# A change to a kernel

A Trainium2 kernel in Tile. Each change is traced through the code before it is run; then its result is given, and at the end why.

## The inputs

From the reference program:

~~~python
D_MODEL = 2048
BATCH = 1
SEQ = 512
DEPTH = 1
DEC_BATCH = 8
DEC_SEQ = 4
PAST_LEN = 1024
PAGE_SIZE = 128
N_BRANCH = 4
BRANCH_W = D_MODEL // N_BRANCH
CHUNK = 128
A_GROUPS = 4
A_GDIM = BRANCH_W // A_GROUPS
CONV_W = 31
H_C = 4
HD = BRANCH_W // H_C
Q_BLOCK = 128
FORGET_BIAS = 3.0
N_MEM = 256
H_M = 4
HD_M = BRANCH_W // H_M
IN_COLS = 12 * BRANCH_W + H_C + N_BRANCH * D_MODEL
ALPHA = (2 * DEPTH) ** 0.25
BETA = (8 * DEPTH) ** -0.25
LN_EPS = 1e-5
kernel_name = 'hybrid_gated_fox_gmlp_conv_step'
_first_inputs = setup_inputs
_narrow_inputs = setup_inputs
~~~

The reference program's inputs, by name, type and shape:

~~~text
x_prompt: float32 [1, 512, 2048]
x_sample: float32 [8, 4, 2048]
mem_prompt: float32 [1, 256, 2048]
cache_k: float32 [1, 80, 128, 4, 128]
cache_v: float32 [1, 80, 128, 4, 128]
cache_logf: float32 [1, 80, 128, 4]
cache_mem_k: float32 [1, 8, 256, 4, 128]
cache_mem_v: float32 [1, 8, 256, 4, 128]
state_conv: float32 [1, 8, 30, 512]
page_table: int32 [8, 8]
w_in: float32 [1, 2048, 14340]
w_mem_k: float32 [1, 2048, 512]
w_mem_v: float32 [1, 2048, 512]
ln_v_g: float32 [1, 512]
ln_v_b: float32 [1, 512]
w_s: float32 [1, 4, 128, 128]
b_s: float32 [1, 4, 128]
w_dw: float32 [1, 31, 512]
b_dw: float32 [1, 512]
ln_c_g: float32 [1, 512]
ln_c_b: float32 [1, 512]
w_pw: float32 [1, 512, 512]
b_pw: float32 [1, 512]
b_f: float32 [1, 4]
w_branch: float32 [1, 4, 512, 2048]
w_out: float32 [1, 2048, 2048]
ln_g: float32 [1, 2048]
ln_b: float32 [1, 2048]
~~~

## The kernel

This version passes the check below. Parts that the changes do not touch are left out, as marked.

~~~python
from contextlib import ExitStack
import concourse.bass as bass
import concourse.tile as tile
from concourse import mybir
from concourse._compat import with_exitstack
F32 = mybir.dt.float32
F32R = mybir.dt.float32r
I32 = mybir.dt.int32
AF = mybir.ActivationFunctionType
ALU = mybir.AluOpType
AX = mybir.AxisListType
D = 2048
BW = 512
KT = D // 128
HALF = 272
NB = 8
NPG = 8
# ... lines 18 to 21 left out
U_A, V_A, G_A, A_B, B_B, G_B, Q_C, K_C, V_C, F_C = [i * BW for i in range(10)]
G_C = F_C + 4
Q_M = G_C + BW
G_M = Q_M + BW
GATE = G_M + BW
class Side:
# ... lines 28 to 36 stand in the diff
        while self.post:
            self.post.pop(0)()
    def _run(self, c):
# ... lines 40 to 43 left out
    def step(self, n):
        n = list(n)
        for i in range(max(n)):
            for c in range(2):
                if i < n[c] and self.q[c] and self._run(c):
                    n[c] = 0
# ... lines 50 to 55 left out
class Piece:
    def __init__(self, **kw):
        self.steps = (2, 1)
        self.after = None
        self.evac = None
        self.__dict__.update(kw)
@with_exitstack
def hybrid_step(ctx: ExitStack, tc: tile.TileContext, I, O):
    nc = tc.nc
    V, S, G, T, SP = nc.vector, nc.scalar, nc.gpsimd, nc.tensor, nc.sync
# ... lines 66 to 78 stand in the diff
        return big.tile(shape, dt, tag="s2", bufs=4, name=nm(n))
    def st(shape, dt=F32, n="st"):
        return big.tile(shape, dt, tag="st", bufs=8, name=nm(n))
    def ps():
        return ps_p.tile([128, 512], F32, tag="ps", name=nm("ps"))
    def accb():
        return acc_p.tile([128, 512], F32, tag="acc", name=nm("acc"))
    def ct(shape, dt=F32, n="c"):
        return const.tile(shape, dt, name=nm(n))
    w_in = I["w_in"][0]
# ... lines 89 to 92 left out
    memp = I["mem_prompt"][0]
    ck = I["cache_k"][0].rearrange("n p h d -> (n p) (h d)")
    cv = I["cache_v"][0].rearrange("n p h d -> (n p) (h d)")
    clf = I["cache_logf"][0].rearrange("n p h -> n (p h)")
    cmk = I["cache_mem_k"][0]
    cmv = I["cache_mem_v"][0]
    side = Side()
    ident = ct([128, 128], n="ident")
    caus = ct([128, 128], n="caus")
    blku = ct([32, 32], n="blku")
# ... lines 103 to 108 stand in the diff
    idx = big.tile([128, 64], I32, tag="ph", bufs=1, name="idx")
    stats = ct([128, 40], n="stats")
    bf8 = ct([8, 1], n="bf8")
    eps = ct([128, 1], n="eps")
    lf = ct([128, 5, 4], n="lf")
    cq = ct([128, 4, 4], n="cq")
    def tri(out, n, sign, op, fill):
        G.affine_select(out=out, in_=out, pattern=[[sign, n]], base=0, channel_multiplier=-sign,
                        compare_op=op, fill=fill)
    def consts_first():
        G.memset(ident, 0.0)
        G.affine_select(out=ident, in_=ident, pattern=[[-1, 128]], base=0, channel_multiplier=1,
                        compare_op=ALU.not_equal, fill=1.0)
    def consts_rest():
        pf = st([128, 1], n="pf")
        G.iota(pf, pattern=[[0, 1]], base=0, channel_multiplier=1, allow_small_or_imprecise_dtypes=True)
        G.dma_start(out=idx, in_=I["page_table"].rearrange("b g -> (b g)").partition_broadcast(128))
        G.memset(eps, EPS)
        V.memset(bf8, 0.0)
        G.dma_start(out=bf8[0:4], in_=I["b_f"].rearrange("o h -> h o"))
# ... lines 129 to 132 left out
        G.affine_select(out=blku, in_=blku, pattern=[[-4, 8], [0, 4]], base=0, channel_multiplier=1,
                        compare_op=ALU.is_ge, fill=0.0)
        V.tensor_copy(out=expd.rearrange("p (h y) -> p h y", h=4), in_=blku.unsqueeze(1).to_broadcast([32, 4, 32]))
        V.tensor_reduce(out=mhead, in_=ident.rearrange("p (h y) -> p h y", h=4), axis=AX.X, op=ALU.add)
        V.memset(ncr.bitcast(F32), 0.0)
        V.tensor_scalar(out=idx, in0=idx, scalar1=128.0, scalar2=pf, op0=ALU.mult, op1=ALU.add)
# ... lines 139 to 142 left out
        for _ in range(6):
# ... lines 144 to 146 left out
        V.tensor_scalar(out=mnew, in0=b[:, 0:32], scalar1=-1.0, scalar2=-NEG, op0=ALU.add, op1=ALU.mult)
        yield
    def t_cconv():
        w = s2([124, 128], n="wdwr")
        G.dma_start(out=w, in_=I["w_dw"][0].rearrange("j (c p) -> (j c) p", p=128))
        c = s2([16, 128], n="cstr")
        for i, k in enumerate(("b_dw", "ln_c_g", "ln_c_b", "b_pw")):
            G.dma_start(out=c[4 * i:4 * i + 4], in_=I[k].rearrange("o (c p) -> (o c) p", p=128))
        for _ in range(4):
            yield
        b = ps()
        T.transpose(b[:, 0:124], w, ident[0:124, 0:124])
        T.transpose(b[:, 128:144], c, ident[0:16, 0:16])
        t = big.tile([128, 140], F32, tag="ph", bufs=1, name="wdwc")
        V.tensor_copy(out=t[:, 0:124], in_=b[:, 0:124])
        V.tensor_copy(out=t[:, 124:140], in_=b[:, 128:144])
        B["wdw"] = t[:, 0:124].rearrange("p (j c) -> p j c", j=31)
        B["cst"] = t[:, 124:140]
        yield
    xhl = [None] * 4
    xraw, xsraw = [None] * 4, [None] * 4
    def x_load(kg):
        a = slot([128, 4, 512], n="xr")
        xraw[kg] = a
# ... lines 171 to 182 stand in the diff
    def split(hi, lo, src):
        S.activation(out=hi, in_=src, func=AF.Copy)
        V.tensor_tensor(out=lo, in0=src, in1=hi.bitcast(F32), op=ALU.subtract)
    def split_later(hi, lo, src, e=V):
        S.activation(out=hi, in_=src, func=AF.Copy)
        side.later(lambda: e.tensor_tensor(out=lo, in0=src, in1=hi.bitcast(F32), op=ALU.subtract))
    def x_make(kg, k):
        a, b = xraw[kg], xsraw[kg]
        if k == 0:
            xhl[kg] = (slot([128, 4, 2, HALF], F32R, n="xh"), slot([128, 4, 2, HALF], F32R, n="xl"))
        h, l = xhl[kg]
        for hf in range(2):
            p = ps()
            for j in range(2):
                T.transpose(p[:, j * 128:(j + 1) * 128], a[:, 2 * hf + j, k * 128:(k + 1) * 128], ident)
            T.transpose(p[:, 256:272], b[:, hf, k * 128:(k + 1) * 128], ident[0:16, 0:16])
# ... lines 199 to 208 stand in the diff
            p.st[c] = [accb() for _ in p.parts]
# ... lines 210 to 225 stand in the diff
            p.later = evac_col(p, 0)
    def evac_col(p, c):
        return [p.fn(c, i, p.st[c][i][:, 0:hi - lo]) for i, (lo, hi) in enumerate(p.parts)]
    def std_evac(p):
        for f in p.later + evac_col(p, 1):
            if f:
# ... lines 232 to 243 stand in the diff
                    if done:
                        done()
                p.evac = ev
            pieces.append(p)
# ... lines 248 to 250 left out
    def add_proj(col, fn, done=None, **kw):
        for m in range(2):
            add_pair(w_in[:, col + m * 256:col + (m + 1) * 256], xmov,
                     lambda c, hf, a, m=m: fn(2 * m + c, hf, a), done if m == 1 else None, **kw)
    def tcols(j):
        return j // 2, (j % 2) * 128
    B = {}
    def blk(n):
        B[n] = slot([128, 4, 2, HALF], n=n)
        return B[n]
    def lazy(n):
        return B[n] if n in B else blk(n)
    tasks = {}
    def ev_qc(c, hf, a):
        S.activation(out=lazy("qc")[:, c, hf, :], in_=a, func=AF.Copy, scale=QS)
    def ev_kc(c, hf, a):
        V.tensor_copy(out=lazy("kc")[:, c, hf, :], in_=a)
    def ev_vc(c, hf, a):
        S.activation(out=lazy("vcT")[:, c, hf, :], in_=a, func=AF.Copy)
    def tok_major(src, j, bank):
        n = 32 if j == 4 else 128
        if j == 4:
            sm = s2([128, 4, 32], n="sm")
            G.tensor_copy(out=sm.rearrange("p c (x y) -> p c x y", x=2), in_=src[:, :, :, 256:272])
        for c in range(4):
            if j == 4:
                i = sm[:, c, :]
            else:
                hf, o = tcols(j)
                i = src[:, c, hf, o:o + 128]
            T.transpose(bank[0:n, c * 128:(c + 1) * 128], i, ident)
# ... lines 282 to 290 left out
    def t_vtok():
        B["vt"] = slot([128, 4, 512], n="vt")
        for j in range(5):
            n = 32 if j == 4 else 128
            b = ps()
            tok_major(B["vcT"], j, b)
            d = vsC if j == 4 else B["vt"][:, j, :]
            V.tensor_copy(out=d, in_=b[0:n])
# ... lines 299 to 308 stand in the diff
        for kt in range(KT):
            for mp in range(2):
                for hf in range(2):
                    T.matmul(out=p.acc[hf][0:8, 0:HALF], lhsT=p.w[:, kt, :],
# ... lines 313 to 322 left out
        V.tensor_copy(out=zs, in_=zf[:, :, 256:272])
# ... lines 324 to 336 left out
        V.tensor_scalar(out=a, in0=z, scalar1=-1.0, scalar2=None, op0=ALU.mult)
        V.tensor_tensor(out=a, in0=a, in1=z, op=ALU.max)
        S.activation(out=e, in_=a, func=AF.Exp, scale=-1.0)
        V.tensor_scalar(out=u, in0=e, scalar1=1.0, scalar2=None, op0=ALU.add)
        S.activation(out=l, in_=u, func=AF.Ln)
        yield
        V.tensor_scalar(out=m, in0=u, scalar1=1.0, scalar2=None, op0=ALU.is_equal)
        V.tensor_scalar(out=a, in0=u, scalar1=-1.0, scalar2=None, op0=ALU.add)
        V.tensor_tensor(out=a, in0=a, in1=m, op=ALU.add)
        V.reciprocal(out=a, in_=a)
        V.tensor_tensor(out=l, in0=l, in1=a, op=ALU.mult)
        V.tensor_tensor(out=l, in0=l, in1=m, op=ALU.add)
        V.tensor_tensor(out=l, in0=l, in1=e, op=ALU.mult)
        V.tensor_scalar(out=z, in0=z, scalar1=0.0, scalar2=None, op0=ALU.min)
        V.tensor_tensor(out=lf, in0=z, in1=l, op=ALU.subtract)
        SP.dma_start(out=O["lfp"].rearrange("(j p) h -> p j h", p=128), in_=lf[:, 0:4, :])
        SP.dma_start(out=O["lfs"], in_=lf[0:32, 4, :])
# ... lines 354 to 359 left out
        lv = lf[:, 0:4, :].rearrange("p j h -> p (j h)")
        T.matmul(out=b[:, 0:16], lhsT=tt[:, 0:128], rhs=lv, start=True, stop=True)
        T.matmul(out=b[:, 16:32], lhsT=tt[:, 128:256], rhs=lv, start=True, stop=True)
        tot = st([128, 4, 4], n="tot")
        V.tensor_copy(out=cq.rearrange("p j h -> p (j h)"), in_=b[:, 0:16])
        V.tensor_copy(out=tot.rearrange("p j h -> p (j h)"), in_=b[:, 16:32])
# ... lines 366 to 374 left out
        V.tensor_scalar(out=nt, in0=b[0:4], scalar1=-1.0, scalar2=None, op0=ALU.mult)
# ... lines 376 to 385 left out
        V.tensor_reduce(out=nmx[:, 0:groups], in_=P, axis=AX.X, op=ALU.max, negate=True)
# ... lines 387 to 393 left out
    def t_attn_c():
        q, k, vt = B["qc"], B["kc"], B["vt"]
        jobs = [(h, qt) for h in range(4) for qt in range(4)]
        Ps, PTs = {}, {}
# ... lines 398 to 416 left out
        def st_t(h, qt):
# ... lines 418 to 422 left out
            PT = s2([128, 512], n="PT")
            S.activation(out=PT[:, 0:n], in_=b[:, 0:n], func=AF.Copy)
            PTs[h, qt] = PT
        def st_v(h, qt):
            hf, o = tcols(qt)
            PT = PTs.pop((h, qt))
# ... lines 429 to 434 left out
        for i in range(n + 2):
# ... lines 436 to 440 left out
            if 0 <= i - 1 < n:
                st_t(*jobs[i - 1])
                yield
# ... lines 444 to 572 stand in the diff
                T.transpose(b[:, pg * 128:(pg + 1) * 128], L[:, o:o + 128], ident)
            for pg in range(pc):
                d = PT[:, kc * pc + pg, :, 0:16].rearrange("p b (h t) -> p b h t", h=4)
                i = b[:, pg * 128:(pg + 1) * 128].rearrange("p (h b t) -> p b h t", h=4, b=8)
                if pg % 2:
                    V.tensor_copy(out=d, in_=i)
                else:
                    S.activation(out=d, in_=i, func=AF.Copy)
# ... lines 581 to 587 stand in the diff
        def final(g, Oa):
            b = ps()
# ... lines 590 to 597 left out
        for i, (g, pg) in enumerate(vo):
            if pg == 0:
                ob = ps()
            vr = vl.pop(i)
# ... lines 602 to 682 stand in the diff
            mem["k"] = [s2([128, 512], n="mk") for _ in range(2)]
            for j in range(2):
                S.activation(out=mem["k"][j], in_=mem["a", 0, j], func=AF.Copy)
                SP.dma_start(out=O["mkp"][j * 128:(j + 1) * 128], in_=mem["k"][j])
# ... lines 687 to 698 left out
    def t_attn_m():
        q, mkv = B["qm"], B["mkv"]
        jobs = [(h, hf) for h in range(4) for hf in range(2)]
        Ps, PTs = {}, {}
# ... lines 703 to 740 left out
    def ev_gate(n, br, wait=()):
        tmp = {}
        def fn(c, hf, a):
            if br not in B:
                side.finish(*[tasks[t] for t in wait])
                B[br] = (slot([128, 4, 2, HALF], F32R, n="bh"), slot([128, 4, 2, HALF], F32R, n="bl"))
            if c % 2 == 0 and hf == 0:
                tmp[0] = kt_t([128, 2, 2, HALF], n="sg")
            sg = tmp[0][:, c % 2, hf, :]
            S.activation(out=sg, in_=a, func=AF.Sigmoid)
            V.tensor_tensor(out=sg, in0=a, in1=sg, op=ALU.mult)
            def rest():
                V.tensor_tensor(out=sg, in0=sg, in1=B[n][:, c, hf, :], op=ALU.mult)
                split(B[br][0][:, c, hf, :], B[br][1][:, c, hf, :], sg)
            return rest
        return fn
    hacc = [None] * 4
    def add_gates(i, br, first, afters=None):
        for m in range(8):
            sgs = {}
            def ev_sig(c, hf, a, sgs=sgs):
                if not sgs:
                    sgs[0] = kt_t([128, 2, 2, HALF], n="gs")
                S.activation(out=sgs[0][:, c, hf, :], in_=a, func=AF.Sigmoid)
            def ev_prod(c, hf, a, sgs=sgs, m=m):
                mt = 2 * m + c
                if hacc[mt // 4] is None:
                    hacc[mt // 4] = slot([128, 4, 2, HALF], n="h")
                hd = hacc[mt // 4][:, mt % 4, hf, :]
                s = sgs[0][:, c, hf, :]
                if first:
                    V.tensor_tensor(out=hd, in0=a, in1=s, op=ALU.mult)
                else:
                    V.tensor_tensor(out=s, in0=a, in1=s, op=ALU.mult)
                    G.tensor_tensor(out=hd, in0=hd, in1=s, op=ALU.add)
            col = GATE + i * D + m * 256
            add_pair(w_in[:, col:col + 256], xmov, ev_sig, after=afters if m == 7 else None)
            add_pair(w_branch[i, :, m * 256:(m + 1) * 256], [lambda: flat(B[br])], ev_prod)
    def ev_va(c, hf, a):
        S.activation(out=lazy("va")[:, c, hf, :], in_=a, func=AF.Gelu_apprx_tanh)
    def ev_ua(c, hf, a):
        S.activation(out=lazy("ua")[:, c, hf, :], in_=a, func=AF.Gelu_apprx_tanh)
    def t_a():
# ... lines 784 to 786 left out
        lng, lnb = cA[:, 1024:1536], cA[:, 1536:2048]
        wsS = cA[0:32, 2048:2176].rearrange("p (g b t) -> p g b t", g=4, b=8)
# ... lines 789 to 800 stand in the diff
        for j in range(5):
            n = 32 if j == 4 else 128
            b = ps()
            tok_major(B["va"], j, b)
            V.bn_stats(out=stt[0:n, j], in_=b[0:n])
# ... lines 806 to 811 stand in the diff
        yield
        for j in (4, 0, 1, 2, 3):
            n = 32 if j == 4 else 128
            d = vs if j == 4 else vt[:, j]
# ... lines 816 to 825 left out
        V.tensor_copy(out=wsT, in_=b)
        yield
        rep = s2([128, 32], n="rep")
        V.tensor_copy(out=rep.rearrange("p (b t) -> p b t", b=8), in_=ident[:, 0:4].unsqueeze(1).to_broadcast([128, 8, 4]))
        b = ps()
        T.matmul(out=b[0:32, 0:512], lhsT=rep, rhs=wsT, start=True, stop=True)
        w4 = s2([32, 4, 4], n="w4")
        V.tensor_copy(out=w4, in_=b[0:32, 0:512].rearrange("p (g t) -> p g t", g=4)[:, :, 0:4])
# ... lines 834 to 855 left out
        V.tensor_tensor(out=t, in0=b[:, 0:128].rearrange("p (g b t) -> p g b t", g=4, b=8),
                        in1=bsb[:, :, 0:4].unsqueeze(2).to_broadcast([128, 4, 8, 4]), op=ALU.add)
        uv = u[:, :, :, 256:272]
        V.tensor_tensor(out=uv, in0=t.rearrange("p g (x b) t -> p g x (b t)", x=2), in1=uv, op=ALU.mult)
        yield
    def ev_ab(c, hf, a):
        S.activation(out=lazy("ab")[:, c, hf, :], in_=a, func=AF.Copy)
# ... lines 863 to 868 left out
        S.activation(out=sg, in_=a, func=AF.Sigmoid)
        ab = B["ab"][:, c, hf, :]
        V.tensor_tensor(out=B["hb"][:, c, 30 + hf * 256:30 + (hf + 1) * 256], in0=ab[:, 0:256], in1=sg[:, 0:256],
                        op=ALU.mult)
        V.tensor_tensor(out=B["hs"][:, c, 4 * hf:4 * hf + 4, 30:34],
                        in0=ab[:, 256:272].rearrange("p (b t) -> p b t", b=4),
                        in1=sg[:, 256:272].rearrange("p (b t) -> p b t", b=4), op=ALU.mult)
    def t_b():
        hb, hs = B["hb"], B["hs"]
        wdw, cst = B["wdw"], B["cst"]
# ... lines 879 to 897 left out
        S.activation(out=o, in_=b[0:30], func=AF.Copy)
        SP.dma_start(out=O["cvp"], in_=o)
# ... lines 900 to 975 left out
        S.activation(out=sg, in_=a, func=AF.Sigmoid)
        V.tensor_tensor(out=lazy("gb")[:, c, hf, :], in0=a, in1=sg, op=ALU.mult)
# ... lines 978 to 981 left out
        V.scalar_tensor_tensor(out=o, in0=a, scalar=B["cst"][:, 12 + c:13 + c], in1=B["gb"][:, c, hf, :], op0=ALU.add,
                               op1=ALU.mult)
# ... lines 984 to 994 left out
    def fin_x(g, j):
        def go():
            t = fin["x", g, j] = slot([128, D], n="xa")
            if j == 2:
                SP.dma_start(out=t[0:32], in_=xs)
            else:
                SP.dma_start(out=t, in_=xp[(2 * g + j) * 128:(2 * g + j + 1) * 128])
            if "st" not in fin:
                fin["st"] = slot([128, 3, 8, 6], n="fst")
        return go
    def fin_p(k):
        def go():
            fin[k] = slot([128, D], n=k)
            SP.dma_start(out=fin[k], in_=I[k][0].partition_broadcast(128))
        return go
# ... lines 1010 to 1032 left out
    def t_ln(g):
# ... lines 1034 to 1051 left out
        for j in js:
            n, mv, r = par[j]
            x = fin["x", g, j]
            for q in range(4):
# ... lines 1056 to 1067 left out
                else:
                    SP.dma_start(out=d, in_=xq)
                for _ in range(4 - g):
                    yield 1
# ... lines 1072 to 1111 stand in the diff
        add_pair(I["w_pw"][0][:, m * 256:(m + 1) * 256], [lambda: flat(B["yhl"])],
                 lambda c, hf, a, m=m: ev_pw(2 * m + c, hf, a))
    add_gates(1, "brB", False, [h_split(0), h_split(1), h_split(2), None])
    marks["out"] = len(pieces)
# ... lines 1116 to 1133 stand in the diff
        for i, p in enumerate(pieces):
            p.i = i
        nload, nconv = 0, 0
        def load():
            nonlocal nload
            pieces[nload].load(pieces[nload])
            nload += 1
        def conv():
# ... lines 1142 to 1169 stand in the diff
                mm_k(pieces[i], pieces[i].mov(), c, k)
            side.flush()
            if j == 11:
# ... lines 1173 to 1187 stand in the diff
                p.after()
        pieces[-1].evac()
        side.finish(*side.q[0])
        side.finish(*[g for q in side.q for g in list(q)])
# ... lines 1192 to 1198 left out
def kernel(**inputs):
# ... lines 1200 to 1210 left out
    for i, shape in enumerate(_OUTS):
        outs.append(nc.dram_tensor(f"out_{i}_dram", shape, _mybir.dt.float32, kind="ExternalOutput").ap())
# ... lines 1213 to 1231 left out
~~~

## The check

Each version is built for the chip and then run in the instruction-level simulator with its race detector on. The run must end, and the outputs must be finite and agree with the reference within bounds. A version can fail by a data race, a semaphore race, a deadlock, NaN or inf, wrong values, a read of memory that it has not written, or a refusal by the build. The simulator fills memory that was never written with NaN and refuses most reads of bytes that still belong to an earlier tile. Tile gives a tile its slot at its first write; tiles of one tag take their slots in the order in which the code first writes them, while other ready work may be reordered; a deadlock over slots is found when the kernel is built. The race detector takes semaphore waits and drains, with what follows from them, as order. Queue order serves between TensorE's matmuls and transposes, except in the row-tile case below; on another engine it does not order a compute instruction's write after an earlier compute instruction's read, whatever the distance. It also counts as data races, when nothing orders them, two engines on one PSUM bank and 32-partition quadrant, reads included; two matmuls from different row tiles of one tiling mode into one bank and quadrant; and two Pool instructions in which different Q7 cores both read or both write the same 16 partitions, the cores being counted from each operand's start partition. A wait on an engine's compute instruction covers its earlier compute instructions. Most reads of SBUF or PSUM bytes last written under another tensor's name are refused, padding included.

## Change 1, to the kernel above

~~~diff
--- before.py
+++ after.py
@@ -28,9 +28,14 @@
     def __init__(self):
         self.q = ([], [])
         self.post = []
+        self.vec = None
     def add(self, gen, chain):
         self.q[chain].append(gen)
         return gen
+    def vector(self, n):
+        for _ in range(n):
+            if self.vec and next(self.vec, self) is self:
+                self.vec = None
     def later(self, f):
         self.post.append(f)
     def flush(self):
@@ -66,13 +71,14 @@
     const = ctx.enter_context(tc.tile_pool(name="const", bufs=1))
     big = ctx.enter_context(tc.tile_pool(name="big", bufs=1))
     acc_p = ctx.enter_context(tc.tile_pool(name="acc", bufs=4, space=bass.MemoryType.PSUM))
+    dram = ctx.enter_context(tc.tile_pool(name="dram", bufs=1, space=bass.MemoryType.DRAM))
     ps_p = ctx.enter_context(tc.tile_pool(name="ps", bufs=4, space=bass.MemoryType.PSUM))
     cnt = [0]
     def nm(p):
         cnt[0] += 1
         return f"{p}{cnt[0]}"
     def slot(shape, dt=F32, n="slot"):
-        return big.tile(shape, dt, tag="slot", bufs=17, name=nm(n))
+        return big.tile(shape, dt, tag="slot", bufs=18, name=nm(n))
     def kt_t(shape, dt=F32, n="kt"):
         return big.tile(shape, dt, tag="kt", bufs=3, name=nm(n))
     def s2(shape, dt=F32, n="s2"):
@@ -103,6 +109,7 @@
     expd = ct([32, 128], n="expd")
     mnew = ct([128, 32], n="mnew")
     mhead = ct([128, 4], n="mhead")
+    cqr = ct([128, 1], n="cqr")
     vsC = ct([64, 512], n="vsC")[32:64]
     ncr = ct([128, 256], F32R, n="ncr")
     nsel = ct([128, 2, 4], F32R, n="nsel")
@@ -171,12 +178,12 @@
         if kg:
             SP.dma_start(out=a, in_=xp[:, kg * 512:(kg + 1) * 512].rearrange("(j p) c -> p j c", p=128))
             return
-        p = pieces[0]
-        p.raw = big.tile([128, 4, 256], F32, tag="raw", bufs=3, name=nm("raw"))
+        for p in pieces[0:2]:
+            p.raw = big.tile([128, 2, 256], F32, tag="raw", bufs=5, name=nm("raw"))
         for k in range(4):
             SP.dma_start(out=a[:, :, k * 128:(k + 1) * 128],
                          in_=xp[:, k * 128:(k + 1) * 128].rearrange("(j p) c -> p j c", p=128))
-            SP.dma_start(out=p.raw[:, k], in_=p.src[k * 128:(k + 1) * 128])
+            SP.dma_start(out=pieces[k // 2].raw[:, k % 2], in_=w_in[k * 128:(k + 1) * 128, Q_C:Q_C + 256])
     def xs_load(kg):
         xsraw[kg] = kt_t([16, 2, 512], n="xsr")
         SP.dma_start(out=xsraw[kg], in_=xs[:, kg * 512:(kg + 1) * 512].rearrange("(j p) c -> p j c", p=16))
@@ -199,10 +206,10 @@
             split(h[:, k, hf, :], l[:, k, hf, :], p[:, 0:HALF])
     pieces = []
     def std_load(p):
-        p.raw = big.tile([128, 4, 256], F32, tag="raw", bufs=3, name=nm("raw"))
+        p.raw = big.tile([128, 2, 256], F32, tag="raw", bufs=5, name=nm("raw"))
         SP.dma_start(out=p.raw, in_=p.src.rearrange("(k p) c -> p k c", p=128))
     def std_conv(p):
-        p.w = big.tile([128, 2, 4, 256], F32R, tag="whl", bufs=3, name=nm("whl"))
+        p.w = big.tile([128, 2, 2, 256], F32R, tag="whl", bufs=4, name=nm("whl"))
         split_later(p.w[:, 0], p.w[:, 1], p.raw, G if marks["dw"] <= p.i < marks["pw"] else V)
     def mm_k(p, mv, c, k):
         if p.first and k == 0:
@@ -210,16 +217,17 @@
         for wp, mp in ((0, 0), (0, 1), (1, 0)):
             for i, (lo, hi) in enumerate(p.parts):
                 T.matmul(out=p.st[c][i][:, 0:hi - lo], lhsT=p.w[:, wp, k, c * 128:(c + 1) * 128],
-                         rhs=mv[mp][:, k, lo:hi], start=p.first and k == 0 and wp == 0 and mp == 0,
-                         stop=p.last and k == 3 and wp == 1)
+                         rhs=mv[mp][:, p.k0 + k, lo:hi], start=p.first and k == 0 and wp == 0 and mp == 0,
+                         stop=p.last and k == 1 and wp == 1)
     def std_mm(p):
         mv = p.mov()
+        n = p.steps
+        if marks["dw"] <= p.i < marks["pw"] and pieces[p.i - 1].last:
+            n = (n[0], 0)
+        side.step(n)
+        side.vector(rate(p.i))
         for c in range(2):
-            n = p.steps
-            if c == 0 and marks["dw"] <= p.i < marks["pw"] and pieces[p.i - 1].last:
-                n = (n[0], 0)
-            side.step(n)
-            for k in range(4):
+            for k in range(2):
                 mm_k(p, mv, c, k)
             side.flush()
         if p.last:
@@ -232,12 +240,12 @@
                 f()
     def add_pair(src, movs, fn, done=None, parts=((0, HALF), (HALF, 2 * HALF)), steps=(2, 1), after=None):
         s = {}
-        n = len(movs)
+        n = 2 * len(movs)
         for g in range(n):
-            p = Piece(src=src[g * 512:(g + 1) * 512], mov=movs[g], first=g == 0, last=g == n - 1, st=s, fn=fn,
-                      load=std_load, conv=std_conv, mm=std_mm, parts=parts, steps=steps)
-            if after:
-                p.after = after[g]
+            p = Piece(src=src[g * 256:(g + 1) * 256], mov=movs[g // 2], k0=2 * (g % 2), first=g == 0, last=g == n - 1,
+                      st=s, fn=fn, load=std_load, conv=std_conv, mm=std_mm, parts=parts, steps=steps)
+            if after and g % 2:
+                p.after = after[g // 2]
             if p.last:
                 def ev(p=p):
                     std_evac(p)
@@ -299,10 +307,10 @@
             SP.dma_start(out=O["vs"] if j == 4 else O["vp"][j * 128:(j + 1) * 128], in_=d)
             yield
     def f_load(p):
-        p.raw = big.tile([128, 16, 4], F32, tag="raw", bufs=3, name=nm("raw"))
+        p.raw = big.tile([128, 16, 4], F32, tag="raw", bufs=5, name=nm("raw"))
         SP.dma_start(out=p.raw, in_=w_in[:, F_C:F_C + 4].rearrange("(k p) c -> p k c", p=128))
     def f_conv(p):
-        p.w = big.tile([128, 16, 8], F32R, tag="whl", bufs=3, name=nm("whl"))
+        p.w = big.tile([128, 16, 8], F32R, tag="whl", bufs=4, name=nm("whl"))
         split(p.w[:, :, 0:4], p.w[:, :, 4:8], p.raw)
     def f_mm(p):
         p.acc = [accb(), accb()]
@@ -444,129 +452,161 @@
             if i < n:
                 st_s(*jobs[i])
                 yield
-    PGS = ((7, 6, 5, 4, 3, 2, 1, 0), (7, 6, 5, 4))
-    def t_decode(q, npg, load_k, load_v, fox):
+    qscr = {k: dram.tile([32, 512], F32, name="q" + k) for k in ("qc", "qm")}
+    S_ = {}
+    def t_qtok(k):
+        b = ps()
+        tok_major(B[k], 4, b)
+        yield
+        t = s2([32, 512], n="qt")
+        V.tensor_copy(out=t, in_=b[0:32])
+        SP.dma_start(out=qscr[k], in_=t)
+        if k == "qc":
+            side.vec = v_scores()
+        yield
+    def v_scores():
+        batches = [("qc", b, NPG) for b in range(3)] + [("qm", b, 2) for b in range(8)] + \
+                  [("qc", b, NPG) for b in range(3, 8)]
+        S_["qc"] = kt_t([128, 1056], n="L")
+        kr = kt_t([128, 2, 512], n="kr")
+        qb = slot([128, 4, 512], n="qb")
+        pages = [(k, b, pg, i) for i, (k, b, n) in enumerate(batches) for pg in range(n)]
+        done = {"qc": 0, "qm": 0}
+        def load_page(n):
+            if n < len(pages):
+                k, b, pg, _ = pages[n]
+                if k == "qc":
+                    gpage(kr[:, n % 2], ck, b, pg)
+                else:
+                    SP.dma_start(out=kr[:, n % 2], in_=cmk[b, pg * 128:(pg + 1) * 128].rearrange("p h d -> p (h d)"))
+        def load_q(i, t):
+            if i < len(batches):
+                k, b, _ = batches[i]
+                r = b * 4 + t
+                SP.dma_start(out=qb[:, t], in_=qscr[k][r:r + 1].rearrange("o c -> (o c)").partition_broadcast(128))
+        load_page(0)
+        for t in range(4):
+            load_q(0, t)
+        for _ in range(24):
+            yield
+        for n, (k, b, pg, i) in enumerate(pages):
+            if k == "qm" and k not in S_:
+                S_[k] = s2([128, 256], n="Lm")
+            for t in range(4):
+                for h in range(4):
+                    o = pg * 128 + h * 32 + b * 4 + t
+                    junk = S_["junk"] if "junk" in S_ else S_.setdefault("junk", ct([128, 128], n="junk"))
+                    V.tensor_tensor_reduce(out=junk, in0=kr[:, n % 2, h * 128:(h + 1) * 128],
+                                           in1=qb[:, t, h * 128:(h + 1) * 128], op0=ALU.mult, op1=ALU.add, scale=1.0,
+                                           scalar=0.0, accum_out=S_[k][:, o:o + 1])
+                    yield
+                if t == 0:
+                    load_page(n + 1)
+                if t == 0 and pg == 0 and i:
+                    load_q(i, 3)
+                if t and pg == batches[i][2] - 1:
+                    load_q(i + 1, t - 1)
+            if pg == batches[i][2] - 1:
+                done[k] += 1
+                if done[k] == 8:
+                    tasks["d" + k] = side.add(t_decode(k), 0)
+    def t_new():
+        while any(tasks["f"] in c for c in side.q):
+            yield
+        L = S_["qc"]
+        prep = kt_t([128, 1088], n="prep")
+        b = ps()
+        T.matmul(out=b[:, 0:4], lhsT=expd, rhs=lf[0:32, 4, :], start=True, stop=True)
+        t4 = st([128, 4], n="t4")
+        V.tensor_tensor(out=t4, in0=b[:, 0:4], in1=mhead, op=ALU.mult)
+        V.tensor_reduce(out=cqr, in_=t4, axis=AX.X, op=ALU.add)
+        nl = prep[0:32, 0:128]
+        V.tensor_scalar(out=nl.rearrange("p (h y) -> p h y", h=4),
+                        in0=lf[0:32, 4, :].unsqueeze(2).to_broadcast([32, 4, 32]), scalar1=-1.0, scalar2=None,
+                        op0=ALU.mult)
+        qn = prep[:, 128:256].rearrange("p (h y) -> p h y", h=4)
+        kn = prep[:, 256:384].rearrange("p (h y) -> p h y", h=4)
+        for d, sr in ((qn, B["qc"]), (kn, B["kc"])):
+            V.tensor_copy(out=d.rearrange("p h (x y) -> p h x y", x=2), in_=sr[:, :, :, 256:272])
+        yield
+        b = ps()
+        T.matmul(out=b[:, 0:32], lhsT=nl, rhs=blku, start=True, stop=False)
+        for h in range(4):
+            T.matmul(out=b[32 * h:32 * h + 32, 0:32], lhsT=qn[:, h], rhs=kn[:, h], start=False, stop=True)
+        V.scalar_tensor_tensor(out=L[:, NPG * 128:NPG * 128 + 32], in0=b[:, 0:32], scalar=cqr, in1=mnew, op0=ALU.add,
+                               op1=ALU.add)
+        yield
+    def t_bias():
+        L = S_["qc"]
+        idxl = st([64, 1], I32, n="idxl")
+        G.dma_start(out=idxl, in_=I["page_table"].rearrange("b (g o) -> (b g) o", o=1))
+        gl = s2([64, 512], n="gl")
+        G.indirect_dma_start(out=gl, out_offset=None, in_=clf,
+                             in_offset=bass.IndirectOffsetOnAxis(ap=idxl[:, 0:1], axis=0))
+        prep = kt_t([128, 1088], n="prep")
+        ts = prep[:, 0:256]
+        G.memset(ts, 1.0)
+        tri(ts[:, 0:128], 128, -1, ALU.is_gt, 0.0)
+        for _ in range(3):
+            yield 1
+        b = ps()
+        for h in range(4):
+            T.transpose(b[:, h * 64:(h + 1) * 64], gl.rearrange("p (s h) -> p h s", h=4)[:, h, :], ident[0:64, 0:64])
+        lp, ls = prep[:, 256:512], prep[:, 512:768]
+        V.tensor_copy(out=lp, in_=b[:, 0:256])
+        lpv, lsv = [t.rearrange("p (y g) -> p g y", g=NPG) for t in (lp, ls)]
+        V.memset(lsv[:, NPG - 1], 0.0)
+        for g in range(NPG - 2, -1, -1):
+            V.tensor_tensor(out=lsv[:, g], in0=lsv[:, g + 1], in1=lpv[:, g + 1], op=ALU.add)
+        yield 1
+        b = ps()
+        T.matmul(out=b[:, 0:256], lhsT=ts[:, 0:128], rhs=lp, start=True, stop=False)
+        T.matmul(out=b[:, 0:256], lhsT=ts[:, 128:256], rhs=ls, start=False, stop=True)
+        lv = L[:, 0:NPG * 128].rearrange("p (g y t) -> p g y t", g=NPG, t=4)
+        V.tensor_tensor(out=lv, in0=lv,
+                        in1=b[:, 0:256].rearrange("p (y g) -> p g y", g=NPG).unsqueeze(3).to_broadcast([128, NPG, 32, 4]),
+                        op=ALU.add)
+        yield 1
+    def t_decode(k):
+        q, L = B[k], S_[k]
+        fox = k == "qc"
+        npg = NPG if fox else 2
+        nv = 2 if fox else 1
         pc = min(npg, 4)
-        nch = npg // pc
-        nk = pc * 128
-        hp = 4 // pc
-        tot = npg * 128 + (32 if fox else 0)
-        L = kt_t([128, tot], n="L")
-        Qz = kt_t([128, 1056], n="Qz")
-        G.memset(Qz, 0.0)
-        for g in range(2):
-            V.tensor_copy(out=Qz[:, g * 528:(g + 1) * 528].rearrange("p (b y) -> p b y", y=132)[:, :, 0:128]
-                          .rearrange("p b (h y) -> p b h y", h=4)[:, :, :, 0:4],
-                          in_=q[:, :, g, 256:272].rearrange("p h (b t) -> p b h t", b=4))
-        order = [(kc, b) for kc in range(nch) for b in range(8)]
-        loaded = {0: load_k(*order[0])}
-        bank = [None]
-        pend = []
-        def qk(kt, kc, b):
-            if b == 0:
-                bank[0] = ps()
-            for h in range(4):
-                T.matmul(out=bank[0][32 * h:32 * h + 32, 0:nk], lhsT=Qz[:, b * 128 + h * 32:b * 128 + h * 32 + 32],
-                         rhs=kt[:, h, :], start=b == 0, stop=b == 7)
-            if b == 7:
-                V.tensor_copy(out=L[:, kc * nk:(kc + 1) * nk], in_=bank[0][:, 0:nk])
-        for i, (kc, b) in enumerate(order):
-            if i + 1 < len(order):
-                loaded[i + 1] = load_k(*order[i + 1])
-            kr = loaded.pop(i)
-            kt = (slot if pc == 4 else kt_t)([128, 4, nk], n="KT")
-            for h0 in range(0, 4, hp):
-                tb = ps()
-                for x in range(hp):
-                    for pg in range(pc):
-                        o = x * nk + pg * 128
-                        T.transpose(tb[:, o:o + 128], kr[:, pg, (h0 + x) * 128:(h0 + x + 1) * 128], ident)
-                kv = kt[:, h0:h0 + hp, :].rearrange("p h k -> p (h k)")
-                if (h0 // hp) % 2:
-                    V.tensor_copy(out=kv, in_=tb)
-                else:
-                    S.activation(out=kv, in_=tb, func=AF.Copy)
-                if pend and h0 == hp:
-                    qk(*pend.pop())
-                yield
-            pend.append((kt, kc, b))
-        yield 1
-        qk(*pend.pop())
-        yield 1
         if fox:
-            while "f" not in tasks or any(tasks["f"] in c for c in side.q):
-                yield 1
-            cqr = st([128, 1], n="cqr")
-            t4 = st([128, 4], n="t4")
-            b = ps()
-            T.matmul(out=b[:, 0:4], lhsT=expd, rhs=lf[0:32, 4, :], start=True, stop=True)
-            V.tensor_tensor(out=t4, in0=b[:, 0:4], in1=mhead, op=ALU.mult)
-            V.tensor_reduce(out=cqr, in_=t4, axis=AX.X, op=ALU.add)
-            yield
-            prep = slot([128, 2176], n="prep")
-            nl = prep[0:32, 0:128]
-            V.tensor_scalar(out=nl.rearrange("p (h y) -> p h y", h=4),
-                            in0=lf[0:32, 4, :].unsqueeze(2).to_broadcast([32, 4, 32]), scalar1=-1.0, scalar2=None,
-                            op0=ALU.mult)
-            qn = prep[:, 128:256].rearrange("p (h y) -> p h y", h=4)
-            kn = prep[:, 256:384].rearrange("p (h y) -> p h y", h=4)
-            for d, sr in ((qn, q), (kn, B["kc"])):
-                V.tensor_copy(out=d.rearrange("p h (x y) -> p h x y", x=2), in_=sr[:, :, :, 256:272])
-            yield 1
-            b = ps()
-            T.matmul(out=b[:, 0:32], lhsT=nl, rhs=blku, start=True, stop=False)
-            for h in range(4):
-                T.matmul(out=b[32 * h:32 * h + 32, 0:32], lhsT=qn[:, h], rhs=kn[:, h], start=False, stop=True)
-            V.scalar_tensor_tensor(out=L[:, npg * 128:tot], in0=b[:, 0:32], scalar=cqr, in1=mnew, op0=ALU.add,
-                                   op1=ALU.add)
-            yield
-            idxl = st([64, 1], I32, n="idxl")
-            G.dma_start(out=idxl, in_=I["page_table"].rearrange("b (g o) -> (b g) o", o=1))
-            gl = prep[0:64, 384:896]
-            G.indirect_dma_start(out=gl, out_offset=None, in_=clf,
-                                 in_offset=bass.IndirectOffsetOnAxis(ap=idxl[:, 0:1], axis=0))
-            tm = kt_t([128, 1024], F32R, n="tm")
-            ts_ = prep[:, 896:1024]
-            G.memset(ts_, 1.0)
-            tri(ts_, 128, -1, ALU.is_gt, 0.0)
-            G.memset(tm[:, 0:896].bitcast(F32), 1.0)
-            V.tensor_copy(out=tm[:, 896:1024], in_=ts_)
-            yield 1
-            b = ps()
-            for h in range(4):
-                T.transpose(b[:, h * 64:(h + 1) * 64], gl.rearrange("p (s h) -> p h s", h=4)[:, h, :], ident[0:64, 0:64])
-            lp = prep[:, 1024:1280].rearrange("p (h b g) -> p h b g", h=4, b=8)
-            S.activation(out=lp.rearrange("p h b g -> p (h b g)"), in_=b[:, 0:256], func=AF.Copy)
-            lr = slot([128, 2, 8, 128], F32R, n="lr")
-            for pg in range(8):
-                src = lp[:, :, :, pg].unsqueeze(3).to_broadcast([128, 4, 8, 4])
-                split_later(lr[:, 0, pg].rearrange("p (h b t) -> p h b t", b=8, h=4),
-                            lr[:, 1, pg].rearrange("p (h b t) -> p h b t", b=8, h=4), src)
-                if pg % 2:
-                    yield 1
-            yield 1
-            for kc in range(nch):
-                b = ps()
-                for pg in PGS[kc]:
-                    i = pg - 4 * kc
-                    w = 512 if i > 3 else (i + 1) * 128
-                    r = tm[:, 0:512] if i > 3 else tm[:, 512 + (3 - i) * 128:1024]
-                    for hl in range(2):
-                        T.matmul(out=b[:, 0:w], lhsT=lr[:, hl, pg], rhs=r, start=pg == PGS[kc][0] and hl == 0,
-                                 stop=pg == PGS[kc][-1] and hl == 1)
-                lv = L[:, kc * nk:(kc + 1) * nk]
-                V.scalar_tensor_tensor(out=lv, in0=b[:, 0:nk], scalar=cqr, in1=lv, op0=ALU.add, op1=ALU.add)
-                yield
+            yield from t_bias()
+        for kc in range(npg // pc):
+            b = ps()
+            for pg in range(pc):
+                o = (kc * pc + pg) * 128
+                T.transpose(b[:, pg * 128:(pg + 1) * 128], L[:, o:o + 128], ident)
+            d = L[:, kc * pc * 128:(kc + 1) * pc * 128]
+            if fox:
+                V.tensor_scalar(out=d, in0=b[:, 0:pc * 128], scalar1=cqr, scalar2=None, op0=ALU.add)
+            else:
+                V.tensor_copy(out=d, in_=b[:, 0:pc * 128])
             yield 1
         scale = softmax(L.rearrange("p (g n) -> p g n", g=1))
         yield 1
         scale()
         yield 1
-        PT = slot([128, npg, 8, 32], n="PTs")
+        vo = [(g, pg) for g in range(2) for pg in range(npg)]
+        vl = {}
+        def load_v(i):
+            if i < len(vo):
+                g, pg = vo[i]
+                vl[i] = slot([128, 4, 512], n="vr")
+                if fox:
+                    for j in range(4):
+                        gpage(vl[i][:, j], cv, 4 * g + j, pg)
+                else:
+                    SP.dma_start(out=vl[i], in_=cmv[4 * g:4 * g + 4, pg * 128:(pg + 1) * 128]
+                                 .rearrange("b p h d -> p b (h d)"))
+        for i in range(nv):
+            load_v(i)
+        PT = (slot if fox else kt_t)([128, npg, 8, 32], n="PTs")
         G.memset(PT[:, :, :, 16:32], 0.0)
-        vo = [(g, pg) for g in range(2) for pg in range(npg)]
-        vl = {i: load_v(*vo[i]) for i in range(2)}
-        for kc in range(nch):
+        for kc in range(npg // pc):
             b = ps()
             for pg in range(pc):
                 o = (kc * pc + pg) * 128
@@ -581,7 +621,7 @@
             yield 1
         if fox:
             b = ps()
-            T.transpose(b[0:32, 0:128], L[:, npg * 128:tot], ident)
+            T.transpose(b[0:32, 0:128], L[:, npg * 128:npg * 128 + 32], ident)
             PnT = s2([64, 128], n="PnT")[32:64]
             V.tensor_copy(out=PnT, in_=b[0:32, 0:128])
         yield 1
@@ -602,81 +642,58 @@
             for j in range(4):
                 T.matmul(out=ob[32 * j:32 * j + 32, :], lhsT=PT[:, pg, 4 * g + j, :], rhs=vr[:, j, :], start=pg == 0,
                          stop=pg == npg - 1)
-            if i + 2 < len(vo):
-                vl[i + 2] = load_v(*vo[i + 2])
+            load_v(i + nv)
             if ready and pg == 1:
                 final(*ready)
             if pg == npg - 1:
                 Oa = s2([128, 512], n="Oall")
                 V.tensor_copy(out=Oa, in_=ob)
                 ready = (g, Oa)
-            yield 1
-            yield 1
+            for _ in range(4 - nv):
+                yield 1
         final(*ready)
         yield
     def gpage(dst, src, b, pg):
         j = b * NPG + pg
         G.indirect_dma_start(out=dst, out_offset=None, in_=src,
                              in_offset=bass.IndirectOffsetOnAxis(ap=idx[:, j:j + 1], axis=0))
-    def gather_k(kc, b):
-        t = slot([128, 4, 512], n="kr")
-        for pg in range(4):
-            gpage(t[:, pg], ck, b, kc * 4 + pg)
-        return t
-    def gather_v(g, pg):
-        t = slot([128, 4, 512], n="vr")
-        for j in range(4):
-            gpage(t[:, j], cv, 4 * g + j, pg)
-        return t
-    def mload_k(kc, b):
-        t = slot([128, 2, 512], n="mkr")
-        SP.dma_start(out=t, in_=cmk[b].rearrange("(g p) h d -> p g (h d)", p=128))
-        return t
-    def mload_v(g, pg):
-        t = slot([128, 4, 512], n="mvr")
-        SP.dma_start(out=t, in_=cmv[4 * g:4 * g + 4, pg * 128:(pg + 1) * 128].rearrange("b p h d -> p b (h d)"))
-        return t
     def ev_qm(c, hf, a):
         S.activation(out=lazy("qm")[:, c, hf, :], in_=a, func=AF.Copy, scale=QS)
     mem = {}
     def m_load(p):
-        p.raw = big.tile([128, 2, 512], F32, tag="raw", bufs=3, name=nm("raw"))
-        SP.dma_start(out=p.raw, in_=p.src.rearrange("(k p) c -> p k c", p=128))
-        if p.wi == 0:
-            if p.kp == 0:
+        p.raw = big.tile([128, 512], F32, tag="raw", bufs=5, name=nm("raw"))
+        SP.dma_start(out=p.raw, in_=p.src)
+        if p.wi == 0 and p.kt % 2 == 0:
+            if p.kt == 0:
                 mem["ring"] = slot([128, 4, 2, 256], n="mr")
-            t = mem["ring"][:, p.kp % 4]
-            SP.dma_start(out=t, in_=memp[:, p.kp * 256:(p.kp + 1) * 256].rearrange("(j p) c -> p j c", p=128))
-            mem["r", p.kp] = t
+            t = mem["ring"][:, p.kt // 2 % 4]
+            SP.dma_start(out=t, in_=memp[:, p.kt * 128:(p.kt + 2) * 128].rearrange("(j p) c -> p j c", p=128))
+            mem["r"] = t
     def m_conv(p):
-        p.w = big.tile([128, 2, 2, 512], F32R, tag="whl", bufs=3, name=nm("whl"))
+        p.w = big.tile([128, 2, 512], F32R, tag="whl", bufs=4, name=nm("whl"))
         split_later(p.w[:, 0], p.w[:, 1], p.raw)
-        if p.wi == 0:
-            t = mem.pop(("r", p.kp))
+        if p.wi == 0 and p.kt % 2 == 0:
+            t = mem["ring"][:, p.kt // 2 % 4]
             b = ps()
             for k in range(2):
                 for j in range(2):
                     T.transpose(b[:, (2 * k + j) * 128:(2 * k + j + 1) * 128], t[:, j, k * 128:(k + 1) * 128], ident)
-            if p.kp == 0:
+            if p.kt == 0:
                 mem["T"] = slot([128, 2, 2, 512], F32R, n="mT")
-            m = mem["T"][:, p.kp % 2]
+            m = mem["T"][:, p.kt // 2 % 2]
             split_later(m[:, 0], m[:, 1], b)
-            mem["t", p.kp] = m
     def m_mm(p):
-        side.step(p.steps)
-        m = mem["t", p.kp]
-        if p.kp == 0:
+        side.step(p.steps if p.wi == 0 else (0, 0))
+        side.vector(rate(p.i) if p.wi == 0 else 0)
+        m = mem["T"][:, p.kt // 2 % 2]
+        if p.kt == 0:
             for j in range(2):
                 mem["a", p.wi, j] = accb()
-        for k in range(2):
-            for j in range(2):
-                for mp, wp in ((0, 0), (0, 1), (1, 0)):
-                    T.matmul(out=mem["a", p.wi, j], lhsT=m[:, mp, (2 * k + j) * 128:(2 * k + j + 1) * 128],
-                             rhs=p.w[:, wp, k, :], start=p.kp == 0 and k == 0 and mp == 0 and wp == 0,
-                             stop=p.kp == 7 and k == 1 and mp == 1)
+        for j in range(2):
+            for mp, wp in ((0, 0), (0, 1), (1, 0)):
+                T.matmul(out=mem["a", p.wi, j], lhsT=m[:, mp, (2 * (p.kt % 2) + j) * 128:(2 * (p.kt % 2) + j + 1) * 128],
+                         rhs=p.w[:, wp], start=p.kt == 0 and mp == 0 and wp == 0, stop=p.kt == 15 and mp == 1)
         side.flush()
-        if p.wi == 1:
-            mem.pop(("t", p.kp))
     def m_evac(p):
         if p.wi == 0:
             B["mkv"] = slot([128, 2048], n="mkv")
@@ -789,12 +806,8 @@
         SP.dma_start(out=cA[:, 512:1024], in_=I["b_s"].rearrange("o g t -> (o g t)").partition_broadcast(128))
         SP.dma_start(out=lng, in_=I["ln_v_g"][0].partition_broadcast(128))
         SP.dma_start(out=lnb, in_=I["ln_v_b"][0].partition_broadcast(128))
-        wr = s2([128, 4, 128], n="wsr")
-        SP.dma_start(out=wr, in_=I["w_s"][0].rearrange("g t s -> t g s"))
-        G.affine_select(out=wr, in_=wr, pattern=[[0, 4], [-1, 128]], base=0, channel_multiplier=1,
-                        compare_op=ALU.is_ge, fill=0.0)
         vt = slot([128, 4, 512], n="vta")
-        vs = s2([32, 512], n="vsa")
+        vs = kt_t([32, 512], n="vsa")
         stt = stats[:, 0:30].rearrange("p (j s) -> p j s", j=5)
         mv = stats[:, 30:40].rearrange("p (j s) -> p j s", j=5)
         V.memset(mv, 1.0)
@@ -806,6 +819,10 @@
             S.activation(out=vs if j == 4 else vt[:, j], in_=b[0:n], func=AF.Copy)
             V.bn_aggr(out=mv[0:n, j], in_=stt[0:n, j])
             yield
+        wr = s2([128, 4, 128], n="wsr")
+        SP.dma_start(out=wr, in_=I["w_s"][0].rearrange("g t s -> t g s"))
+        G.affine_select(out=wr, in_=wr, pattern=[[0, 4], [-1, 128]], base=0, channel_multiplier=1,
+                        compare_op=ALU.is_ge, fill=0.0)
         rstd = st([128, 5], n="rstd")
         S.activation(out=rstd, in_=mv[:, :, 1], func=AF.Sqrt, bias=eps)
         V.reciprocal(out=rstd, in_=rstd)
@@ -1072,40 +1089,42 @@
         for d, xq in behind:
             S.dma_start(out=d, in_=xq)
     def qc_done():
-        tasks["dk"] = side.add(t_decode(B["qc"], NPG, gather_k, gather_v, True), 0)
+        side.add(t_qtok("qc"), 1)
     def kc_done():
         tasks["ko"] = side.add(t_kout(), 1)
+        side.add(t_new(), 1)
     def vc_done():
         tasks["vt"] = side.add(t_vtok(), 1)
         tasks["ac"] = side.add(t_attn_c(), 1)
     def qm_done():
-        tasks["dm"] = side.add(t_decode(B["qm"], 2, mload_k, mload_v, False), 0)
+        side.add(t_qtok("qm"), 0)
     add_proj(Q_C, ev_qc, qc_done)
-    fp = Piece(load=f_load, conv=f_conv, mm=f_mm)
+    fp = Piece(load=f_load, conv=f_conv, mm=f_mm, last=True)
     fp.evac = lambda: f_evac(fp)
     pieces.append(fp)
     add_proj(K_C, ev_kc, kc_done)
     add_proj(V_C, ev_vc, vc_done)
-    add_proj(Q_M, ev_qm)
-    for kp in range(8):
+    add_proj(Q_M, ev_qm, qm_done)
+    for kt in range(KT):
         for wi, w in enumerate(("w_mem_k", "w_mem_v")):
-            p = Piece(load=m_load, conv=m_conv, mm=m_mm, wi=wi, kp=kp, src=I[w][0][kp * 256:(kp + 1) * 256])
-            if kp == 7:
+            p = Piece(load=m_load, conv=m_conv, mm=m_mm, wi=wi, kt=kt, last=kt == KT - 1, src=I[w][0][kt * 128:(kt + 1) * 128])
+            if kt == KT - 1:
                 p.evac = lambda p=p: m_evac(p)
             pieces.append(p)
-    marks = {"qm": len(pieces) - 16}
-    add_proj(V_A, ev_va, lambda: tasks.__setitem__("a", side.add(t_a(), 1)))
+    marks = {}
+    add_proj(V_A, ev_va, lambda: tasks.__setitem__("a", side.add(t_a(), 0)))
     add_proj(U_A, ev_ua, lambda: B.__setitem__("ua_done", 1))
-    add_proj(G_C, ev_gate("qc", "brC", ("dk", "ac")))
-    add_gates(2, "brC", True)
-    add_proj(G_M, ev_gate("qm", "brM", ("dm", "am")))
+    add_proj(G_A, ev_gate("ua", "brA", ("a",)))
+    marks["gates"] = len(pieces)
+    add_gates(0, "brA", True)
+    add_proj(G_M, ev_gate("qm", "brM", ("am", "dqm")))
     add_gates(3, "brM", False)
     marks["conv"] = len(pieces)
     add_proj(A_B, ev_ab)
     add_proj(B_B, ev_bb, lambda: tasks.__setitem__("b", side.add(t_b(), 1)))
-    marks["dw"] = len(pieces) + 4
-    add_proj(G_A, ev_gate("ua", "brA", ("a",)))
-    add_gates(0, "brA", False)
+    marks["dw"] = len(pieces) + 8
+    add_proj(G_C, ev_gate("qc", "brC", ("ac", "dqc")))
+    add_gates(2, "brC", False)
     add_proj(G_B, ev_gb)
     marks["pw"] = len(pieces)
     for m in range(2):
@@ -1116,18 +1135,19 @@
     for g in range(2):
         for m in range(8):
             add_pair(w_out[:, m * 256:(m + 1) * 256], hmov, ev_out(g), done_out(g, m), parts=OPARTS[g:g + 1], steps=(1, 1))
+    def rate(i):
+        return 5
     at = {
-        marks["qm"]: qm_done,
         marks["conv"]: lambda: side.add(t_cconv(), 1),
         marks["pw"]: lambda: side.finish(tasks["b"]),
         marks["out"]: h_split(3),
-        marks["out"] + 1: fin_x(0, 0),
-        marks["out"] + 2: fin_x(0, 1),
-        marks["out"] + 3: fin_x(0, 2),
-        marks["out"] + 8: fin_p("ln_g"),
-        marks["out"] + 12: fin_p("ln_b"),
-        marks["out"] + 22: fin_x(1, 0),
-        marks["out"] + 26: fin_x(1, 1),
+        marks["out"] + 2: fin_x(0, 0),
+        marks["out"] + 4: fin_x(0, 1),
+        marks["out"] + 6: fin_x(0, 2),
+        marks["out"] + 16: fin_p("ln_g"),
+        marks["out"] + 24: fin_p("ln_b"),
+        marks["out"] + 44: fin_x(1, 0),
+        marks["out"] + 52: fin_x(1, 1),
     }
     with tc.manual_schedule():
         n = len(pieces)
@@ -1142,28 +1162,31 @@
             nonlocal nconv
             pieces[nconv].conv(pieces[nconv])
             nconv += 1
-            while nload < min(nconv + 2, n):
+            while nload < min(nconv + 4, n):
                 load()
         consts_first()
         xs_load(0)
         x_load(0)
-        nload = 1
+        nload = 2
         for kg in (1, 2):
             xs_load(kg)
             x_load(kg)
             load()
-        seq = [(i, k) for i in range(4) for k in range(4)]
-        p = pieces[0]
-        p.w = big.tile([128, 2, 4, 256], F32R, tag="whl", bufs=3, name=nm("whl"))
-        nconv = 1
+        seq = [(i, k) for i in range(8) for k in range(2)]
+        nconv = 2
+        for p in pieces[0:2]:
+            p.w = big.tile([128, 2, 2, 256], F32R, tag="whl", bufs=4, name=nm("whl"))
+        def first(k):
+            p = pieces[k // 2]
+            split(p.w[:, 0, k % 2], p.w[:, 1, k % 2], p.raw[:, k % 2])
         x_make(0, 0)
-        split(p.w[:, 0, 0], p.w[:, 1, 0], p.raw[:, 0])
+        first(0)
         x_load(3)
         for j, (i, k) in enumerate(seq):
             if j + 1 < len(seq):
-                x_make(*seq[j + 1])
+                x_make((j + 1) // 4, (j + 1) % 4)
             if j < 3:
-                split(p.w[:, 0, j + 1], p.w[:, 1, j + 1], p.raw[:, j + 1])
+                first(j + 1)
             if k == 1:
                 conv()
             for c in range(2):
@@ -1173,15 +1196,15 @@
                 consts_rest()
             if j == 3:
                 xs_load(3)
-        pieces[3].later = evac_col(pieces[3], 0)
+        pieces[7].later = evac_col(pieces[7], 0)
         tasks["mn"] = side.add(t_mnew(), 1)
-        for i in range(4, n):
+        for i in range(8, n):
             p = pieces[i]
             if i and pieces[i - 1].evac:
                 pieces[i - 1].evac()
             if i in at:
                 at[i]()
-            while nconv <= min(i + 2, n - 1):
+            while nconv <= min(i + 3, n - 1):
                 conv()
             p.mm(p)
             if p.after:
~~~

### Trace

1. The hunks in order.
 - `Side` gains `vec` and `vector(n)`.
 - A DRAM pool is added, and tag slot goes from 17 to 18.
 - New const `cqr`, and `junk` is made later.
 - raw goes from 3 buffers of 4 KiB to 5 of 2 KiB. whl goes from 3 of 8 KiB to 4 of 4 KiB.
 - Pieces cover 256 rows: `k0`, two k per piece, `n = 2 * len(movs)`. f and mem pieces follow.
 - Decode scores move to VectorE (`t_qtok`, `v_scores`, `t_new`, `t_bias`, `t_decode(k)`). They use kt for `L`, `kr`, `prep` and for `PT` when not fox; s2 for `Lm`, `gl`, `qt`; slot for `qb`, `vr`.
 - `t_a` moves `vs` to kt and `wr` later.
 - The piece order changes: G_A and gates 0 first, then G_M and gates 3, conv, G_C and gates 2. `at` and the start-up loop are rescaled.

2. Space. raw 12288 to 10240 and whl 24576 to 16384 give -10240. One slot adds 4*2*272*4 = 8704, `junk` 512, `cqr` a few bytes. The kt maximum stays 1088*4 = 4352. The net is below zero, so space closes.

3. Do the halved pieces still cover the contraction? For g=0..7, `src[g * 256:(g + 1) * 256]`, `movs[g // 2]`, `k0 = 2*(g % 2)`. g=0 uses rows 0-255 with k 0,1; g=5 uses rows 1280-1535 with movs[2], k 2,3; g=7 ends with `k == 1 and wp == 1` as stop. `start` stays on the very first matmul of each bank. Start-up: `seq` has 16 entries, and j+1 = 4 maps to `x_make(1, 0)`. `first(k)` splits pieces 0 and 1 from raws written by `x_load(0)`. This agrees.

4. Score layout. `o = pg*128 + h*32 + b*4 + t` puts keys on partitions and (h, b, t) on columns. `t_bias` views L as (g, y, t) with y = h*8+b, and its transposes place h at `h*64` and (b, g) inside, so `p (y g)` agrees. `t_decode` transposes each 128 block and writes it back after PE has read it into PSUM. `ts[:, 0:128]` is the strict triangle, the rest ones against later-page sums. The formulas hold.

5. Operands. `tensor_tensor_reduce` takes two SBUF inputs from partition 0. `qscr` is written by `SP.dma_start(out=qscr[k], in_=t)` before `load_q` is coded, as `side.vec` is set after it for qc. For qm, `t_qtok("qm")` goes to chain 0 at about piece 65, while qm scores start after 24+384 vector steps, near piece 117. `load_q` therefore meets written rows.

6. How long do `L` and `kr` hold kt slots? Both come from kt, which has `bufs=3`. `L` is written from the first score and read until `t_decode("qc")` has transposed it into `PT` and `PnT`; `kr` is one tile rotated by `n % 2`, live until the last score. Pages are 24 qc, 16 qm, 40 qc, 16 steps each: 24 + 1280 = 1304 steps at `return 5` per std piece.

7. Piece numbers: Q_C 0-15, f 16, K_C 17-32, V_C 33-48, Q_M 49-64, mem 65-96 (only `wi == 0` steps, 16 of 32), V_A 97-112, U_A 113-128, G_A 129-144, gates 0 at 145-224 (8 pairs of 8+2), G_M 225-240, gates 3 at 241-320, conv 321. `t_qtok` follows `t_mnew` in chain 1, so `vec` starts near piece 20. qm scores end at step 665, the 133rd stepping piece: 45 through 64, 16 in mem, 72 more from 97, hence about piece 168. `t_decode("qm")` is thus added inside gates 0, with `kr` and `L` still live for five qc batches.

8. Does its `PT` fit? `PT = (slot if fox else kt_t)([128, npg, 8, 32], n="PTs")` is a third kt tile. The bodies of `_run` are left out; `if ... self._run(c): n[c] = 0` suggests `yield 1` ends that chain's turn for the piece. `PT` is written about three turns in and read by four vo items, each followed by `range(4 - nv)` = 3 turns: about 11 pieces of life.

9. The fourth kt tile: `sgs[0] = kt_t([128, 2, 2, HALF], n="gs")` is first written by `S.activation` when each 8-piece gate pair ends, and last read by `ev_prod` after the two branch pieces. This recurs every 10 pieces. Suppose `PT` is first written near 172 and the `gs` for m=2 is written at the end of 172. `L`, `kr` and `PT` fill the three slots. ScalarE's sigmoid then waits for matmuls coded near 183. `tc.manual_schedule()` keeps ScalarE's instructions in code order, so the following hi conversions `S.activation(out=hi, ...)` wait behind it. TensorE has weights about three pieces ahead, and the next gate pair needs the accumulator banks that the blocked evacuation holds. It never reaches the last reader of `PT`.

10. Could the alignment save it? A `gs` write within about two pieces of the last `PT` matmul would resolve. But with period 10 and a life near 11, the previous `gs` would then be live when `PT` is first written. `PT` would wait for `ev_prod` on VectorE, while the VectorE copies into `PT` stand ahead of `ev_prod` in that queue. Both alignments close a cycle. The escape would be running the whole decode in the `finish` call of G_M, but chain 0 is stepped from 168 on, with `t_a` already finished by G_A's wait.

11. A second place: `idx` is `tag="ph", bufs=1`, and `wdwc` in `t_cconv` uses the same slot. `t_cconv` is added at 321 and writes `wdwc` about five turns later. The qc scores end at step 1304, near piece 296; `t_decode("qc")` then takes about 11 turns before its vo loop of 16 items at two turns each, whose `gpage(vl[i][:, j], cv, ...)` read `idx` until about 333. In the old order `dk` was finished by G_C before conv; now the wait on `dqc` stands in G_C, after conv. VectorE's copy into `wdwc` would wait for gathers coded later, which hang on `vr` slots freed by TensorE, which needs VectorE's lo halves. This margin is smaller, but the direction is the same.

12. Remaining: `vs` in kt lives within `t_a`, finished before G_A's `sg` is made. `prep` in `t_new` is third beside `L` and `kr`, early on. `prep` in `t_bias` comes after `kr` is done. These fit.

13. Weighing: no arithmetic or legality fault appeared. The kt ring is asked for `L`, `kr`, `PT` and `gs` at once with three slots, and `ph` probably for two tiles with one. Both are slot cycles that the build would find before any simulation. The uncertainty lies in the unseen stepping lines. The forecast is a deadlock over slots.

Verdict before the run: it deadlocks (chance of passing: 17 in 100).

### Result

The version deadlocked.

~~~text
DeadlockException: Deadlock detected!
Tile gs782_6848 (needed by I-6849, InstActivation from kernel.py::781) is waiting for a slot of tag 'kt' of pool 'big' (bufs=3); all of that tag's slots are held by L133_968, PTs774_6733, kr134_969.
Tile raw790_6893 (needed by I-6894, InstDMACopy from kernel.py::210) is waiting for a slot of tag 'raw' of pool 'big' (bufs=5); all of that tag's slots are held by raw770_6693, raw772_6729, raw777_6775, raw779_6809, raw784_6855.
Tile acc785_6862 (needed by I-6864, InstMatmult from kernel.py::219) is waiting for a slot of tag 'acc' of pool 'acc' (bufs=4); all of that tag's slots are held by acc756_6546, acc757_6547, acc758_6561, acc759_6562.
If the tiles on a line above must be live at the same time, raise bufs= for their tag or give some of them another tag.
  line 1251, in kernel: with _tile.TileContext(nc) as tc:
~~~

## Trying a fix

Steps 8 and 9 found it: `gs782` waits while `L133`, `kr134` and `PTs774` fill the three `kt` slots; the raw and acc lines follow from that. A repair takes the non-fox `PT` out of `kt`. Step 11's second clash, `idx` against `wdwc` in the single `ph` slot, is mended too.

~~~diff
--- before.py
+++ after.py
@@ -114,5 +114,5 @@
     ncr = ct([128, 256], F32R, n="ncr")
     nsel = ct([128, 2, 4], F32R, n="nsel")
-    idx = big.tile([128, 64], I32, tag="ph", bufs=1, name="idx")
+    idx = ct([128, 64], I32, n="idx")
     stats = ct([128, 40], n="stats")
     bf8 = ct([8, 1], n="bf8")
@@ -605,5 +605,5 @@
         for i in range(nv):
             load_v(i)
-        PT = (slot if fox else kt_t)([128, npg, 8, 32], n="PTs")
+        PT = slot([128, npg, 8, 32], n="PTs")
         G.memset(PT[:, :, :, 16:32], 0.0)
         for kc in range(npg // pc):
~~~

`L`, `kr` and one gate tile fit three `kt` slots. In gates 0 tag slot holds eight x tiles, `qb`, `qc`, `qm`, two `brA`, up to three `hacc`, `vr` and `PT`: 18 of 18, if `mkv` is free by then, which is likely. `idx` costs 256 bytes of roughly 1000 left. Later slot pressure near conv, where left-out lines allocate, and values never yet simulated are the main risks. Chance of passing: 62 in 100.

The patched version passed the check.

The run confirms that the patched version passes every part of the check; it was not run on a chip. Moving the non-fox `PT` to tag slot cures the cycle over `kt` and adds no explicit dependency; the tile now waits for a free buffer of tag slot instead. It gives up one slot buffer for the life of that `PT`, and the `idx` line 256 bytes of space. No run tested the `idx` line alone, so the clash on `ph` is not proven. That `mkv` is free by then was a guess at left-out lines.

## Why change 1 failed

The message's own rule decides: tiles that must be live at the same time need as many `bufs`, or another tag. In the kernel before the change, `L` and `Qz` in `kt` lived only inside `t_decode`, and its `PT` always came from tag slot. On `ph`, G_C's wait on `dk` stood before the conv pieces, so the gathers that read `idx` were coded before `wdwc`.

On a chip. The build stops while the instructions are being ordered, so no program exists and nothing reaches a chip.

The trace in hindsight. The forecast was right. Steps 6 to 9 decided it. One detail of step 9 is false: "the next gate pair needs the accumulator banks that the blocked evacuation holds". The next pair coded is the branch pair of the same `m`, and it already asks for four banks. The stepping behind `_run`, and the start near piece 20, rested on left-out lines, so the piece numbers built on them are likely only. The message settles step 10's doubt: `gs` waits, not `PT`. The second forecast fault, `wdwc` against `idx` on `ph`, was tested by no run alone; the patched version takes `idx` off that tag together with the cure for `kt`.

To carry over. When a change makes tiles of a shared tag long-lived, count every tile of that tag first written while they live, other generators' and evacuations' included, against `bufs`, and see whether the release lies behind the waiting write.
